# A change to a kernel

A Trainium2 kernel in raw Bass. Each change is traced through the code before it is run; then its result is given, and at the end why.

## The inputs

From the reference program:

~~~python
D_MODEL = 1024
BATCH = 1
SEQ = 256
DEPTH = 1
NSA_WIDTH = D_MODEL // 2
POOL_WIDTH = D_MODEL // 4
SGU_WIDTH = D_MODEL // 4
MIX_WIDTH = NSA_WIDTH + POOL_WIDTH + SGU_WIDTH
NSA_HEADS = 8
NSA_KV_GROUPS = 2
HEADS_PER_GROUP = NSA_HEADS // NSA_KV_GROUPS
HEAD_DIM = NSA_WIDTH // NSA_HEADS
KV_WIDTH = NSA_KV_GROUPS * HEAD_DIM
GATE_WIDTH = NSA_HEADS * 3
CMP_STRIDE = 16
CMP_LEN = 2 * CMP_STRIDE
CMP_HIDDEN = 2 * HEAD_DIM
SEL_BLOCK = 64
SEL_TOPK = 16
N_LOCAL_SEL = 2
SEL_RATIO = SEL_BLOCK // CMP_STRIDE
SEL_AGG = (1.0, 2.0, 2.0, 2.0, 1.0)
FORCE_SCORE = 1e9
WINDOW = 512
Q_BLOCK = 128
REL_BUCKETS = 32
REL_MAX_DIST = 1024
POOL_WINDOWS = (2, 4, 8, 16)
POOL_GROUPS = len(POOL_WINDOWS)
POOL_CH = POOL_WIDTH // POOL_GROUPS
SGU_GROUPS = 4
SGU_CH = SGU_WIDTH // SGU_GROUPS
SGU_CHUNK = 128
IN_WIDTHS = (NSA_WIDTH, KV_WIDTH, KV_WIDTH, KV_WIDTH, KV_WIDTH, KV_WIDTH, KV_WIDTH,
             GATE_WIDTH, POOL_WIDTH, SGU_WIDTH, SGU_WIDTH)
MEM_LEN = 256
def setup_inputs(seed=0):
    out = dict(first_inputs(seed))
    for name, value in second_inputs(seed + 1).items():
        if name != "x":
            out[name + "_2"] = value
    return out
def setup_inputs(seed=0):
    import zlib
    import numpy as np
    out = dict(_drawn_inputs(seed))
    spreads = {}
    factors = {'cmp_b1': 8.0,
     'cmp_b2': 8.0,
     'sgu_norm_b': 8.0,
     'conv_b': 6.864,
     'mlstm_head_norm_w_2': 7.432}
    for name, (base, spread) in spreads.items():
        noise = np.random.default_rng([zlib.crc32(name.encode()), seed]).standard_normal(out[name].shape)
        drawn = base * np.exp(spread * noise) if base else spread * noise
        out[name] = __import__('jax').numpy.asarray(drawn.astype(out[name].dtype))
    for name, factor in factors.items():
        out[name] = (out[name] * factor).astype(out[name].dtype)
    return out
~~~

## The kernel

This version passes the check below. Parts that the changes do not touch are left out, as marked.

~~~python
from contextlib import ExitStack
import concourse.bass as bass
from concourse import mybir
F32 = mybir.dt.float32
F32R = mybir.dt.float32r
ALU = mybir.AluOpType
ACT = mybir.ActivationFunctionType
AX = mybir.AxisListType
P = 128
S = 256
META = 16
T = META + S
D = 1024
KT = D // P
HEADS, GROUPS, HD = 8, 2, 64
NCMP = 15
CSTRIDE = 16
CMP_FIRST = P // CSTRIDE - 1
FFN_TILES = 22
E_TILES = 16
# ... lines 21 to 25 left out
STRIPS = 4
STRIP = P // STRIPS
SLOTS = 4
# ... lines 29 to 33 left out
CHUNK = {}
NCHUNKS = 0
for _name, _n in _LAYOUT:
    CHUNK[_name] = NCHUNKS
    NCHUNKS += _n
_TILES = dict(sgu_v=1, cmp=1, vsw=1, sgu_mix=1, pool_mix=2, mv=2, mv2=2, down=8, conv_out=8, lout=2)
TILE = {}
_t = 0
for _name, _n in _LAYOUT:
    TILE[_name] = _t
# ... lines 44 to 55 left out
NORM_X, NORM_MEM, NORM_MIX, NORM_X1, NORM_MEMOUT, NORM_X2, NORM_FFN, NORM_H0, NORM_H1, NORM_FINAL = range(10)
PRE_X, PRE_H1 = range(2)
RAW_X1, RAW_X2, RAW_H0, RAW_H1 = range(4)
ACT_MEM = 4
ACT_FFN = ACT_MEM + MEM_HEADS
# ... lines 61 to 67 stand in the diff
def span(k, w):
    return slice(k * w, (k + 1) * w) if isinstance(k, int) else bass.ds(k * w, w)
class Chain:
    def __init__(self, eng, sem):
        self.eng, self.sem, self.count = eng, sem, 0
        self.earlier = 0
    def begin_round(self, i, notes):
        self.earlier, self.body_end = notes * i, self.count + notes
    def end_rounds(self, rounds, notes):
        assert self.count == self.body_end
        self.earlier, self.count = 0, self.count + notes * (rounds - 1)
# ... lines 79 to 84 left out
    def link(self, ins):
        self.note(ins)
        self.wait()
def build(nc, weights, x_in, mem_in, meta_in, params, final_gain, rel_bias, onehot, out, bias_rows):
    with ExitStack() as ctx:
        def sb(name, shape, dt=F32):
            return ctx.enter_context(nc.sbuf_tensor(name, shape, dt))
        def sem(name):
            return ctx.enter_context(nc.semaphore(name))
# ... lines 94 to 96 left out
        w_hi = sb("w_hi", [P, SLOTS, D], F32R)
        w_lo = sb("w_lo", [P, SLOTS, D], F32R)
        XR = sb("XR", [P, KT, T])
        XH = sb("XH", [P, KT, T], F32R)
# ... lines 101 to 103 left out
        AH = sb("AH", [P, E_TILES * T], F32R)
        AL = sb("AL", [P, E_TILES * T], F32R)
        cst = sb("cst", [P, NCOLS])
        ident = sb("ident", [P, P])
        ones_d = sb("ones_d", [P, P])
# ... lines 109 to 111 left out
        SQ = sb("SQ", [P, KT, T])
        root = sb("root", [P, T // STRIPS])
        rstd = sb("rstd", [P, T])
        root_m = sb("root_m", [P, T])
        rstd_m = sb("rstd_m", [P, T])
        rb = sb("rb", [33, HEADS])
# ... lines 118 to 120 left out
        def col(name, i=0, w=1):
            return cst[:, COL[name] + i:COL[name] + i + w]
# ... lines 123 to 134 left out
        bias = ar(0, HEADS, S)
# ... lines 136 to 155 left out
        KTm = ar(8448, KT, S)
        VM = ar(0, KT, 2, P)
        hot = ar(10496, 512)
        vec = ar(11008, 512)
        stats = ar(11520, 2, 6)
        mv = ar(11532, 2, 2)
# ... lines 162 to 167 left out
        SS = sb("SS", [P, T])
        pick = sb("pick", [P, STRIPS])
        final_row = ar(3584, D)
        scaled = ar(0, 2, 512)
# ... lines 172 to 189 left out
        Ut = ar(1536, 2, S)
        cT = ar(0, T)
        CX = ar(512, T + 2)
        SZ = ar(1024, T)
        ZZ = ar(1536, T)
        Yc = ar(2048, T)
        Fc = ar(2560, T)
        rstd2 = ar(3072, T)
        lk = yv.rearrange("p (a b) -> p a b", a=KT)
        lq = sqv[:, 0:2048].rearrange("p (a b) -> p a b", a=KT)
# ... lines 200 to 222 left out
        ACC = [psum("acc0", 512), psum("acc1", 512)]
        SC = psum("scores", 1024)
# ... lines 225 to 232 stand in the diff
            sem("rf_zero"), sem("sum_ready"), sem("cmp_hidden"), sem("cmp_copied"), sem("rest_pool"))
# ... lines 234 to 236 left out
        hi_ready, lo_ready, chunk_done = sem("hi_ready"), sem("lo_ready"), sem("chunk_done")
        evacuated = [sem("evacuated0"), sem("evacuated1")]
        consts_ready = sem("consts_ready")
# ... lines 240 to 246 stand in the diff
        mem_normed, mem_hi, mem_lo = sem("mem_normed"), sem("mem_hi"), sem("mem_lo")
        rstd_ready = sem("rstd_ready")
        y_ready, x_updated = sem("y_ready"), sem("x_updated")
        act_ready, act_hi, act_lo = sem("act_ready"), sem("act_hi"), sem("act_lo")
        bias_vec, bias_copied = sem("bias_vec"), sem("bias_copied")
# ... lines 252 to 276 left out
            [sem("final_ready0"), sem("final_ready1")])
# ... lines 278 to 283 stand in the diff
            eng.wait_ge(chunk_done, n + 1 + 4 * i)
        def freed(ins, t):
            ins.then_inc(evacuated[t % 2], 1)
        def wait_y(eng, update):
# ... lines 288 to 295 left out
        def raw_parts(lo):
            return (lambda k: XH[:, k, lo:T]), (lambda k: XL[:, k, lo:T])
        def l_in(part, lo):
            return lambda k: part[:, (8 + k) * T + lo:(9 + k) * T]
# ... lines 300 to 337 left out
        def _(pool):
            chain = Chain(pool, pool_steps)
            def sum_squares(ready, lo):
                ready(0)
                for m in range(1, KT - 1):
                    ready(m)
                    ins = nc.gpsimd.tensor_tensor(SS[:, lo:T], SQ[:, 0, lo:T] if m == 1 else SS[:, lo:T], SQ[:, m, lo:T], ALU.add)
# ... lines 345 to 354 stand in the diff
                    nc.gpsimd.tensor_tensor(l(k), SQ[:, k, lo:T], h(k).bitcast(F32), ALU.subtract).then_inc(rest_pool, 1)
            nc.gpsimd.memset(ones_d[:, :], 1.0 / D).then_inc(consts_ready, 1)
# ... lines 357 to 361 left out
            nc.gpsimd.affine_select(out=pick[:, :], in_=pick[:, :], compare_op=ALU.not_equal, fill=1.0, base=0,
                                    pattern=[[-STRIP, STRIPS]], channel_multiplier=1).then_inc(consts_ready, 1)
            nc.gpsimd.affine_select(out=ident[:, :], in_=ident[:, :], compare_op=ALU.not_equal, fill=1.0, base=0,
                                    pattern=[[-1, P]], channel_multiplier=1).then_inc(consts_ready, 1)
            nc.gpsimd.affine_select(out=sel[:, :, :], in_=sel[:, :, :], compare_op=ALU.not_equal, fill=1.0, base=0,
# ... lines 367 to 380 stand in the diff
            nc.gpsimd.memset(Sc[:, 0, :, CMP_FIRST:NCMP], MASKED).then_inc(sc_masked, 1)
# ... lines 382 to 407 left out
            for update, name in enumerate(("w_out", "mo", "down")):
                if name == "down":
                    def ffn_pool(p, i, hidden, rest):
# ... lines 411 to 414 left out
                        nc.gpsimd.tensor_tensor(rest, Ft[:, p % 2, :], hidden.bitcast(F32), ALU.subtract).then_inc(act_lo, 1)
                    with pool.Fori(0, 8) as i:
                        for p in (0, 1):
                            ffn_pool(p, i, a_hi(p + 2 * i), a_lo(p + 2 * i))
# ... lines 419 to 425 stand in the diff
            sum_squares(lambda m: pool.wait_ge(sq_ready, SQ_H1 + m + 1), 0)
            rest(PRE_H1, 0, l_in(AH, 0), l_in(AL, 0))
# ... lines 428 to 442 left out
        def _(act):
            chain = Chain(act, act_steps)
            def hi(n, i=0):
                act.wait_ge(weights_loaded[n % SLOTS], 16 * (n // SLOTS + 1) + 16 * i)
                if n >= SLOTS:
                    act.wait_ge(chunk_done, n - SLOTS + 1 + 4 * i)
                nc.scalar.activation(w_hi[:, n % SLOTS, :], raw[:, n % SLOTS, :], ACT.Copy).then_inc(hi_ready, 1)
            def ahead(n, i=0):
                if n + AHEAD < NCHUNKS:
# ... lines 452 to 479 stand in the diff
                if m == KT - 1:
                    wait_chunk(act, n)
                    nc.scalar.activation(SQ[:, m, META:T], acc(t)[:, 0:S], ACT.Square).then_inc(last_sq, 1)
# ... lines 483 to 498 left out
            for k in range(KT):
                to_hi(PRE_X, META, raw_parts(META)[0], k)
            hi(3)
            act.wait_ge(bias_vec, 1)
            nc.scalar.activation(vec[0:HEADS, :], OB[0][0:HEADS, :], ACT.Copy).then_inc(bias_copied, 1)
            n, t = CHUNK["kc"], TILE["kc"]
            wait_chunk(act, n)
            for g in range(GROUPS):
                src = acc(t)[g * HD:(g + 1) * HD, 0:S]
                chain.note(nc.scalar.activation(KC2[0:HD, 0, g, :], src, ACT.Copy))
# ... lines 509 to 515 left out
            nc.scalar.activation(KTm[:, :, :], mem_raw, ACT.Square).then_inc(mem_sq, 1)
            ahead(CHUNK["vsw"])
# ... lines 518 to 525 stand in the diff
                n, t = CHUNK["q"] + j, TILE["q"] + j
                ahead(n)
# ... lines 528 to 533 stand in the diff
                    for r in range(4):
                        nc.scalar.activation(hc[:, :, r, 0:NCMP], OB[0][:, 0:32].rearrange("p (g c) -> p g c", g=2)[:, :, 0:NCMP],
                                             ACT.Gelu_apprx_tanh, bias=col("cmp_b1", 1)).then_inc(cmp_copied, 1)
# ... lines 537 to 612 left out
            def v_act(name, q):
                n, t = CHUNK[name] + 2 * q, TILE[name] + q
                wait_chunk(act, n + 1)
# ... lines 616 to 631 stand in the diff
# ... lines 632 to 670 left out
            for m in range(KT):
                n, t = CHUNK["mo"] + m, TILE["mo"] + m
# ... lines 673 to 687 stand in the diff
                    if hidden is not None:
                        (ffn_gelu, ffn_hidden)[v](p - 1, i, hidden)
# ... lines 690 to 703 left out
            for m in range(KT):
                n, t = CHUNK["down"] + 3 * m, TILE["down"] + m
                for c in range(3):
# ... lines 707 to 727 stand in the diff
# ... lines 728 to 730 left out
                nc.scalar.activation(XH[:, m, :], XR[:, m, :], ACT.Copy, scale=col("g_mlstm", m)).then_inc(raw_hi, 1)
# ... lines 732 to 813 left out
            for b in range(2):
                chain.link(square_half(2 + b))
                act.wait_ge(half_based, 1)
                nc.scalar.activation(small[:, 46 + b:47 + b], small[:, 42 + b:43 + b], ACT.Sqrt, bias=small[:, 44 + b:45 + b],
                                     scale=1.0 / D).then_inc(final_root, 1)
            for b in range(2):
                act.wait_ge(final_rstd, b + 1)
# ... lines 821 to 843 stand in the diff
                sum_strips(SS[:, T - w:T], w, True, False)
                last_ready()
                sum_strips(SQ[:, KT - 1, T - w:T], w, False, True).then_inc(stat_ready, 1)
            def stat_y(e, count):
                stat_sum(e, count, lambda: pe.wait_ge(last_sq, count), S)
# ... lines 849 to 861 stand in the diff
                    if between and j == KT // 2:
# ... lines 863 to 872 stand in the diff
# ... lines 873 to 886 left out
            def xh(k):
                return XH[:, k, META:T]
            def xl(k):
                return XL[:, k, META:T]
            def xha(k):
# ... lines 892 to 899 stand in the diff
            pe.wait_ge(rel_loaded, 32)
            nc.tensor.matmul(OB[0][0:HEADS, :], rb[:, :], hot[0:33, :], start=True, stop=True).then_inc(bias_vec, 1)
# ... lines 902 to 914 stand in the diff
                begin(n + 1, t, c == 0)
                o = acc(t)[0:64, 0:S].rearrange("p (r c) -> p r c", r=2)
                for k in range(KT):
                    j, cols = KT * c + k, slice(k * P, (k + 1) * P)
                    rows = slice(2048 + 64 * j, 2048 + 64 * (j + 1))
                    nc.tensor.matmul(o, AH[:, rows], slots(w_hi, n, cols), start=(j == 0), stop=False)
# ... lines 921 to 927 stand in the diff
            nc.tensor.transpose(OB[1][:, 0:32], ch[0:32, 0:P], ident[0:32, 0:32])
            nc.tensor.transpose(OB[0][:, 0:32], ch[32:64, P:S], ident[32:64, 32:64]).then_inc(cmp_hidden, 1)
            for j in range(1, 3):
                chunk(CHUNK["q"] + j, TILE["q"] + j, xh, xl, S)
# ... lines 932 to 941 left out
# ... lines 942 to 948 stand in the diff
# ... lines 949 to 1063 left out
            def raw_ready(u):
                return lambda k: pe.wait_ge(raw_lo, 8 * u + k + 1)
# ... lines 1066 to 1085 left out
            def m_pv(h):
# ... lines 1087 to 1091 left out
                for v in range(2):
                    for m in range(2):
# ... lines 1094 to 1104 stand in the diff
                    m_qk(1)
# ... lines 1106 to 1120 left out
            for m in range(KT):
                chunk(CHUNK["mo"] + m, TILE["mo"] + m, a_hi, a_lo, S,
                      ready=(lambda k: pe.wait_ge(act_lo, ACT_MEM + k // 2 + 1)) if m == 0 else None)
            stat_y(NORM_MEMOUT, 2)
# ... lines 1125 to 1139 stand in the diff
                          nk=min(8, FFN_TILES - 8 * c), total=FFN_TILES,
                          ready=(lambda k: pe.wait_ge(act_lo, ACT_FFN + k + 1)) if m == 0 else None)
            stat_y(NORM_FFN, 3)
# ... lines 1143 to 1157 stand in the diff
                          k0=8 * c, total=E_TILES, ready=(lambda k: pe.wait_ge(act_lo, ACT_CONV + k + 1)) if m == 0 else None)
            chunk(CHUNK["lgates"], TILE["lgates"], xha, xla, T, ready=raw_ready(RAW_H1))
            stat_sum(NORM_H1, 4, lambda: pe.wait_ge(sq_ready, SQ_H1 + KT), T)
# ... lines 1161 to 1167 stand in the diff
                        last = nc.tensor.transpose(OB[0][0:w, 4 * s:4 * s + 4], gA[0:LHEADS, lo:lo + w], ident[0:LHEADS, 0:LHEADS])
# ... lines 1169 to 1263 left out
        def _(dve):
# ... lines 1265 to 1270 left out
            def ahead(n, i=0):
                if n + AHEAD < NCHUNKS:
                    lo(n + AHEAD, i)
            def invert_root(e, w):
# ... lines 1275 to 1318 stand in the diff
            V.memset(rb[32:33, :], MASKED).then_inc(consts_ready, 1)
            V.memset(small[:, 158:159], EPS).then_inc(consts_ready, 1)
            lo(0)
# ... lines 1322 to 1328 stand in the diff
            ahead(CHUNK["kc"])
# ... lines 1330 to 1371 left out
# ... lines 1372 to 1382 stand in the diff
            dve.wait_ge(kc_zero, 1)
# ... lines 1384 to 1395 left out
            chain.wait()
# ... lines 1397 to 1402 stand in the diff
                if k < KT - 1:
# ... lines 1404 to 1538 left out
                V.tensor_tensor(a_lo(6 + j), vg[:, j, :], a_hi(6 + j).bitcast(F32), ALU.subtract).then_inc(mix_lo, 1)
# ... lines 1540 to 1550 stand in the diff
                V.tensor_reduce(small[:, 16 + 2 * h:18 + 2 * h], SC[:, (h % 2) * 512:(h % 2) * 512 + 512].rearrange("p (b m) -> p b m", b=2),
# ... lines 1552 to 1584 left out
            m_lo(3)
# ... lines 1586 to 1591 stand in the diff
            def ffn_dve(p, i, first=False):
                for v in range(2):
                    n, t = CHUNK["up"] + 2 * p + v, TILE["up"] + 2 * p + v
# ... lines 1595 to 1606 stand in the diff
                chain.link(V.scalar_tensor_tensor(out=dst[:, 1:S], in0=Ut[:, v, 0:S - 1], scalar=taps[:, span(p + 2 * i, 1), 4 * v + 1],
                                                  in1=dst[:, 1:S], op0=ALU.mult, op1=ALU.add))
                V.scalar_tensor_tensor(out=dst[:, 2:S], in0=Ut[:, v, 0:S - 2], scalar=taps[:, span(p + 2 * i, 1), 4 * v],
                                       in1=dst[:, 2:S], op0=ALU.mult, op1=ALU.add).then_inc(u_tapped, 1)
# ... lines 1611 to 1618 left out
            ffn_taps(FFN_TILES - 1, 1, 0)
# ... lines 1620 to 1658 stand in the diff
# ... lines 1659 to 1808 left out
    q, kc, vc, ks, vs, kw, vw, gt, pin, u, v = np.split(w, np.cumsum([512] + [128] * 6 + [24, 256, 256]), axis=1)
# ... lines 1810 to 1817 left out
    mv = lin(a["w_mv"][0])
    parts += lin(a["w_mk"][0]) + lin(a["w_out"][0]) + pairs_of("mv", mv[0:4]) + lin(a["w_mq"][0]) + pairs_of("mv2", mv[4:8])
    parts += lin(a["w_mo"][0])
    up = a["w_up"][0]
# ... lines 1822 to 1829 left out
    lq, lk, lv, lo, lz, lg = np.split(a["mlstm_in_w_2"][0], [1024, 2048, 4096, 6144, 8192], axis=1)
# ... lines 1831 to 1905 left out
~~~

## The check

Each version is built for the chip and then run in the instruction-level simulator with its race detector on. The run must end, and the outputs must be finite and agree with the reference within bounds. A version can fail by a data race, a semaphore race, a deadlock, NaN or inf, wrong values, a read of memory that it has not written, or a refusal by the build. The simulator fills memory that was never written with NaN and refuses most reads of bytes that still belong to an earlier tile. The race detector takes semaphore waits and drains, with what follows from them, as order. Queue order serves between TensorE's matmuls and transposes, except in the row-tile case below; on another engine it does not order a compute instruction's write after an earlier compute instruction's read, whatever the distance. It also counts as data races, when nothing orders them, two engines on one PSUM bank and 32-partition quadrant, reads included; two matmuls from different row tiles of one tiling mode into one bank and quadrant; and two Pool instructions in which different Q7 cores both read or both write the same 16 partitions, the cores being counted from each operand's start partition. A wait on an engine's compute instruction covers its earlier compute instructions. Most reads of SBUF or PSUM bytes last written under another tensor's name are refused, padding included.

## Change 1, to the kernel above

~~~diff
--- before.py
+++ after.py
@@ -61,7 +61,7 @@
 ACT_CONV = ACT_FFN + FFN_TILES
 ACT_LSTM = ACT_CONV + E_TILES
 SQ_H1, SQ_FINAL = 32, 40
-WARM, WARM_SPREAD = 7, 20
+WARM, WARM_SPREAD = 4, 10
 WARM_START, WARM_X = 10, 12
 L_KEYS = ((P, 0, 0), (P, P - META, S), (META, S - META, 2 * S - P + META))
 L_PROBS = 2 * S - P + 2 * META
@@ -225,8 +225,8 @@
         PTB = psum("turned", 1024)
         OB = [psum("outs0", 512), psum("outs1", 512)]
         spread_at = P
-        def spread(w):
-            return OB[1][:, spread_at:spread_at + w]
+        def spread(w, bank=OB[1]):
+            return bank[:, spread_at:spread_at + w]
         x_loaded = [sem("x_loaded0"), sem("x_loaded1")]
         meta_loaded, mem_loaded, params_loaded, gains_loaded = sem("meta_loaded"), sem("mem_loaded"), sem("params_loaded"), sem("gains_loaded")
         rf_zero, sum_ready, cmp_hidden, cmp_copied, rest_pool = (
@@ -240,7 +240,7 @@
         sgu_masked = sem("sgu_masked")
         sq_ready, stat_ready, root_ready = sem("sq_ready"), sem("stat_ready"), sem("root_ready")
         inverted, rstd_spread = sem("inverted"), sem("rstd_spread")
-        mem_sq, last_sq, mem_summed, pair_summed, l_summed = sem("mem_sq"), sem("last_sq"), sem("mem_summed"), sem("pair_summed"), sem("l_summed")
+        mem_sq, last_sq, l_summed, mem_rstd = sem("mem_sq"), sem("last_sq"), sem("l_summed"), sem("mem_rstd")
         raw_hi, raw_lo, squared_rstd, u_tapped = sem("raw_hi"), sem("raw_lo"), sem("squared_rstd"), sem("u_tapped")
         c_conv, c_scaled = sem("c_conv"), sem("c_scaled")
         normed, normed_hi, normed_lo = sem("normed"), sem("normed_hi"), sem("normed_lo")
@@ -278,6 +278,10 @@
         vec_steps, act_steps, pool_steps = sem("vec_steps"), sem("act_steps"), sem("pool_steps")
         def acc(t):
             return ACC[t % 2]
+        def up_acc(r):
+            return acc(TILE["up"] + r)[:, span(r // 2, S)]
+        def conv_acc(r):
+            return acc(TILE["conv_in"] + r)[:, 0:T] if r < 2 else SC[:, (r - 2) * 512:(r - 2) * 512 + T]
         def wait_evacuated(eng, t, i=0):
             eng.wait_ge(evacuated[t % 2], t // 2 + 1 + 2 * i)
         def wait_chunk(eng, n, i=0):
@@ -345,10 +349,6 @@
                     if m < KT - 2:
                         chain.link(ins)
                 ins.then_inc(sum_ready, 1)
-            def sum_pairs(count, lo):
-                for k in range(0, KT, 2):
-                    pool.wait_ge(sq_ready, 8 * count + k + 2)
-                    nc.gpsimd.tensor_tensor(SQ[:, k, lo:T], SQ[:, k, lo:T], SQ[:, k + 1, lo:T], ALU.add).then_inc(pair_summed, 1)
             def rest(pre, lo, h, l):
                 for k in range(1, KT, 2):
                     pool.wait_ge(normed_hi, 8 * pre + k + 1)
@@ -367,14 +367,6 @@
                                     pattern=[[-1, LHEADS], [0, P]], channel_multiplier=1).then_inc(consts_ready, 1)
             pool.wait_ge(consts_ready, 8)
             nc.gpsimd.memset(AR[:, 2048:3072], 0.0).then_inc(rf_zero, 1)
-            sum_pairs(0, META)
-            rest(PRE_X, META, *raw_parts(META))
-            pool.wait_ge(mem_sq, 1)
-            for half in (4, 2, 1):
-                ins = nc.gpsimd.tensor_tensor(KTm[:, 0:half, :], KTm[:, 0:half, :], KTm[:, half:2 * half, :], ALU.add)
-                if half > 1:
-                    chain.link(ins)
-            ins.then_inc(mem_summed, 1)
             nc.gpsimd.memset(hc[:, :, :, :], 0.0).then_inc(hc_zero, 1)
             nc.gpsimd.memset(VX[:, :, :, :], 0.0).then_inc(vx_zero, 1)
             nc.gpsimd.memset(kcmp[:, :, :, :], 0.0).then_inc(kc_zero, 1)
@@ -419,7 +411,6 @@
                     for p in range(16, FFN_TILES):
                         ffn_pool(p, 0, ffn_hi(p), ffn_lo(p))
                 sum_squares(lambda m: wait_evacuated(pool, TILE[name] + m), META)
-                sum_pairs(update + 1, 0 if name == "down" else META)
             with pool.Fori(0, E_TILES) as i:
                 pool.wait_ge(c_conv, i + 1)
                 nc.gpsimd.tensor_tensor(Yc, Yc, rstd[:, :], ALU.mult).then_inc(c_scaled, 1)
@@ -452,28 +443,25 @@
                     hi(n + AHEAD, i)
             def load_root():
                 nc.scalar.activation(small[:, 157:158], eps_col, ACT.Sqrt)
-            def take_root(e, w, loaded=False):
+            def take_root(e, w, loaded=False, stat=OB[1]):
                 if not loaded:
                     load_root()
                 act.wait_ge(stat_ready, e + 1)
-                nc.scalar.activation(root[:, 0:w // STRIPS], OB[1][:, 0:w // STRIPS], ACT.Sqrt, bias=eps_col).then_inc(root_ready, 1)
+                nc.scalar.activation(root[:, 0:w // STRIPS], stat[:, 0:w // STRIPS], ACT.Sqrt, bias=eps_col).then_inc(root_ready, 1)
             def keep_rstd(e, w):
-                act.wait_ge(rstd_spread, max(e, 1))
+                act.wait_ge(rstd_spread, e + 1)
                 nc.scalar.activation(rstd[:, T - w:T], spread(w), ACT.Copy).then_inc(rstd_ready, 1)
             def to_hi(pre, lo, dst, k):
                 act.wait_ge(normed, 8 * pre + k + 1)
                 nc.scalar.activation(dst(k), SQ[:, k, lo:T], ACT.Copy).then_inc(normed_hi, 1)
-            def wait_x(update, k):
-                act.wait_ge(x_updated, KT // 2 * update + k // 2 + 1)
-            def raw_to_hi(lo, u, gain):
-                dst = raw_parts(lo)[0]
-                for k in range(KT):
-                    wait_x(u, k)
-                    nc.scalar.activation(dst(k), XR[:, k, lo:T], ACT.Copy, scale=col(gain, k)).then_inc(raw_hi, 1)
-            def square_x(lo, update):
+            def to_hi_and_square(lo, u, gain, fill=None):
                 for k in range(0, KT, 2):
-                    wait_x(update, k + 1)
+                    act.wait_ge(x_updated, KT // 2 * u + k // 2 + 1)
+                    for j in (k, k + 1):
+                        nc.scalar.activation(XH[:, j, lo:T], XR[:, j, lo:T], ACT.Copy, scale=col(gain, j)).then_inc(raw_hi, 1)
                     nc.scalar.activation(SQ[:, k:k + 2, lo:T], XR[:, k:k + 2, lo:T], ACT.Square).then_inc(sq_ready, 2)
+                    if fill:
+                        fill(k // 2)
             def to_y(t, m, gain, n):
                 if m == KT // 2:
                     load_root()
@@ -518,8 +506,7 @@
             ahead(CHUNK["vsw"] + 1)
             ahead(CHUNK["ks"])
             ahead(CHUNK["kw"])
-            act.wait_ge(stat_ready, NORM_MEM + 1)
-            nc.scalar.activation(root_m[:, 0:S], PTB[:, 0:S], ACT.Sqrt, bias=eps_col).then_inc(root_ready, 1)
+            take_root(NORM_MEM, S, loaded=True, stat=PTB)
             for c in range(4):
                 ahead(CHUNK["cmp"] + c)
             for j in range(4):
@@ -528,6 +515,8 @@
                 wait_chunk(act, n)
                 freed(nc.scalar.mul(qT[:, j, :], acc(t)[:, 0:S], HD ** -0.5), t)
                 if j == 0:
+                    act.wait_ge(rstd_spread, NORM_MEM + 1)
+                    nc.scalar.activation(rstd_m[:, 0:S], spread(S, PTB), ACT.Copy).then_inc(mem_rstd, 1)
                     act.wait_ge(cmp_hidden, 1)
                     nc.scalar.activation(hk, OB[1][:, 0:32], ACT.Gelu_apprx_tanh, bias=col("cmp_b1", 0)).then_inc(cmp_copied, 1)
                     act.wait_ge(hc_zero, 1)
@@ -616,16 +605,18 @@
                 h = q + (2 if name == "mv2" else 0)
                 freed(nc.scalar.activation(VM[:, 2 * h:2 * h + 2, :, :].rearrange("p r b c -> p b r c"),
                                            acc(t)[:, :].rearrange("p (b r c) -> p b r c", b=2, r=2), ACT.Copy), t)
+            take_root(NORM_MIX, S, loaded=True)
             ahead(CHUNK["mv"])
-            take_root(NORM_MIX, S, loaded=True)
-            ahead(CHUNK["mv"] + 1)
-            raw_to_hi(META, RAW_X1, "g_mem_pre")
-            v_act("mv", 0)
+            def mv_fill(q):
+                if q == 1:
+                    ahead(CHUNK["mv"] + 1)
+                if q == 2:
+                    v_act("mv", 0)
+            to_hi_and_square(META, 0, "g_mem_pre", mv_fill)
             ahead(CHUNK["mv"] + 2)
-            square_x(META, 0)
+            take_root(NORM_X1, S, loaded=True)
             v_act("mv", 1)
             ahead(CHUNK["mv"] + 3)
-            take_root(NORM_X1, S)
             keep_rstd(NORM_X1, S)
             def m_exp(h):
                 act.wait_ge(m_max, h + 1)
@@ -673,15 +664,17 @@
                 ahead(n)
                 to_y(t, m, "g_mem_post", n)
             take_root(NORM_MEMOUT, S, loaded=True)
-            raw_to_hi(META, RAW_X2, "g_ffn_pre")
-            square_x(META, 1)
-            take_root(NORM_X2, S)
+            ahead(CHUNK["up"])
+            to_hi_and_square(META, 1, "g_ffn_pre")
+            ahead(CHUNK["up"] + 1)
+            take_root(NORM_X2, S, loaded=True)
             keep_rstd(NORM_X2, S)
             taps = col("ffn_conv", 0, 176).rearrange("p (a b) -> p a b", b=8)
             def ffn_act(p, i, hidden):
                 for v in range(2):
                     n, t = CHUNK["up"] + 2 * p + v, TILE["up"] + 2 * p + v
-                    ahead(n, i)
+                    if hidden is not None:
+                        ahead(n, i)
                     wait_evacuated(act, t, i)
                     nc.scalar.activation((Gt, Vt)[v][:, p % 2, :], Ut[:, v, :], ACT.Identity, bias=taps[:, span(p + 2 * i, 1), 4 * v + 3],
                                          scale=taps[:, span(p + 2 * i, 1), 4 * v + 2]).then_inc(f_init, 1)
@@ -707,21 +700,23 @@
                     ahead(n + c)
                 to_y(t, m, "g_ffn_post", n + 2)
             take_root(NORM_FFN, S, loaded=True)
+            ahead(CHUNK["conv_in"])
             act.wait_ge(meta_loaded, 16)
-            raw_to_hi(0, RAW_H0, "g_conv")
-            square_x(0, 2)
-            take_root(NORM_H0, T)
+            to_hi_and_square(0, 2, "g_conv")
+            ahead(CHUNK["conv_in"] + 1)
+            take_root(NORM_H0, T, loaded=True)
             keep_rstd(NORM_H0, T)
-            def conv_act(i):
+            def conv_act(i, first=False):
                 n, t = CHUNK["conv_in"], TILE["conv_in"]
-                for c in range(3):
+                for c in range(2 if first else 0, 3):
                     ahead(n + c, i)
                 wait_evacuated(act, t + 2, i)
                 nc.scalar.activation(SZ, ZZ, ACT.Sigmoid).then_inc(c_sig, 1)
                 ahead(n + 3, i)
                 wait_evacuated(act, t + 3, i)
                 nc.scalar.activation(a_hi(i, T), Fc, ACT.Copy).then_inc(act_hi, 1)
-            with act.Fori(0, E_TILES) as i:
+            conv_act(0, first=True)
+            with act.Fori(1, E_TILES) as i:
                 conv_act(i)
             for m in range(KT):
                 n, t = CHUNK["conv_out"] + 2 * m, TILE["conv_out"] + m
@@ -821,23 +816,24 @@
                 nc.scalar.activation(final[:, b, 0:512], scaled[:, b, :], ACT.Copy, scale=small[:, 48 + b:49 + b]).then_inc(final_ready[b], 1)
         @block.tensor
         def _(pe):
-            def sum_strips(src, w, start, stop):
+            def sum_strips(src, w, start, stop, bank=OB[1]):
                 w //= STRIPS
                 for r in range(STRIPS):
-                    last = nc.tensor.matmul(OB[1][r * STRIP:(r + 1) * STRIP, 0:w], ones_d[:, 0:STRIP], src[:, r * w:(r + 1) * w],
+                    last = nc.tensor.matmul(bank[r * STRIP:(r + 1) * STRIP, 0:w], ones_d[:, 0:STRIP], src[:, r * w:(r + 1) * w],
                                             start=start, stop=stop)
                 return last
-            def spread_rstd(e, w):
-                pe.wait_ge(inverted, max(e, 1))
+            def spread_rstd(e, w, bank=OB[1]):
+                pe.wait_ge(inverted, e + 1)
                 w //= STRIPS
                 for r in range(STRIPS):
-                    last = nc.tensor.matmul(OB[1][:, spread_at + r * w:spread_at + (r + 1) * w], pick[:, r:r + 1].to_broadcast([P, P]),
+                    last = nc.tensor.matmul(bank[:, spread_at + r * w:spread_at + (r + 1) * w], pick[:, r:r + 1].to_broadcast([P, P]),
                                             root[:, 0:w], start=True, stop=True)
                 last.then_inc(rstd_spread, 1)
             def stat_x(e, count, w):
-                for k in range(0, KT, 2):
-                    pe.wait_ge(pair_summed, 4 * count + k // 2 + 1)
-                    last = sum_strips(SQ[:, k, T - w:T], w, k == 0, k == KT - 2)
+                for k in range(KT):
+                    if k % 2 == 0:
+                        pe.wait_ge(sq_ready, KT * count + k + 2)
+                    last = sum_strips(SQ[:, k, T - w:T], w, k == 0, k == KT - 1)
                 last.then_inc(stat_ready, 1)
             def stat_sum(e, count, last_ready, w):
                 pe.wait_ge(sum_ready, count)
@@ -849,13 +845,28 @@
             def keep_warm(products):
                 for _ in range(products):
                     nc.tensor.matmul(SC[:, 0:P], ones_d[:, :], ident[:, :], start=True, stop=True)
-            def begin(n, t, first, i=0):
+            def begin(n, t, first, i=0, depth=2):
                 pe.wait_ge(lo_ready, n + 1 + 4 * i)
                 if first and t >= 2:
-                    pe.wait_ge(evacuated[t % 2], t // 2 + 2 * i)
-            def chunk(n, t, xh, xl, w, i=0, k0=0, nk=KT, total=KT, ready=None, order=None, between=None):
-                begin(n, t, k0 == 0, i)
+                    pe.wait_ge(evacuated[t % 2], t // 2 - depth // 2 + 1 + 2 * i)
+            def three(o, n, j, h, l, start, stop):
                 s = n % SLOTS
+                wh, wl = w_hi[:, s, j * P:(j + 1) * P], w_lo[:, s, j * P:(j + 1) * P]
+                nc.tensor.matmul(o, wh, h, start=start, stop=False)
+                nc.tensor.matmul(o, wh, l, start=False, stop=False)
+                return nc.tensor.matmul(o, wl, h, start=False, stop=stop)
+            def side_by_side(n, t, o, xh, xl, ready):
+                for c in range(2):
+                    begin(n + c, t + c, True)
+                for k in range(KT):
+                    ready(k)
+                    for c in range(2):
+                        last = three(o(c), n + c, k, xh(k), xl(k), k == 0, k == KT - 1)
+                        if k == KT - 1:
+                            last.then_inc(chunk_done, 1)
+            def chunk(n, t, xh, xl, w, i=0, k0=0, nk=KT, total=KT, ready=None, order=None, between=None, o=None, depth=2):
+                begin(n, t, k0 == 0, i, depth)
+                o = acc(t)[:, 0:w] if o is None else o
                 order = order or range(k0, k0 + nk)
                 for k in order:
                     j = k - k0
@@ -863,10 +874,7 @@
                         between()
                     if ready:
                         ready(k)
-                    wh, wl = w_hi[:, s, j * P:(j + 1) * P], w_lo[:, s, j * P:(j + 1) * P]
-                    nc.tensor.matmul(acc(t)[:, 0:w], wh, xh(k), start=(k0 == 0 and k == order[0]), stop=False)
-                    nc.tensor.matmul(acc(t)[:, 0:w], wh, xl(k), start=False, stop=False)
-                    last = nc.tensor.matmul(acc(t)[:, 0:w], wl, xh(k), start=False, stop=(k0 + nk == total and k == order[-1]))
+                    last = three(o, n, j, xh(k), xl(k), k0 == 0 and k == order[0], k0 + nk == total and k == order[-1])
                 last.then_inc(chunk_done, 1)
             def slots(part, n, cols):
                 a, b = sorted((n % SLOTS, (n + 1) % SLOTS))
@@ -892,8 +900,13 @@
                 return XH[:, k, :]
             def xla(k):
                 return XL[:, k, :]
-            def pre_ready(pre):
-                return lambda k: pe.wait_ge((normed_lo, rest_pool)[k % 2], 4 * pre + k // 2 + 1)
+            def x_ready(k):
+                pe.wait_ge(normed_lo, k + 1)
+            def h1_ready(k):
+                if k % 2 == 0:
+                    pe.wait_ge(normed_lo, KT + k // 2 + 1)
+                else:
+                    pe.wait_ge(rest_pool, k // 2 + 1)
             pe.wait_ge(consts_ready, 8)
             keep_warm(WARM_START)
             stat_x(NORM_X, 0, S)
@@ -902,13 +915,15 @@
             keep_warm(WARM_X)
             spread_rstd(NORM_X, S)
             keep_warm(WARM_X)
-            chunk(CHUNK["kc"], TILE["kc"], xh, xl, S, ready=pre_ready(PRE_X))
+            chunk(CHUNK["kc"], TILE["kc"], xh, xl, S, ready=x_ready)
             chunk(CHUNK["vc"], TILE["vc"], xh, xl, S)
             pair_tokens(CHUNK["vsw"], TILE["vsw"], xh, xl)
             chunk(CHUNK["ks"], TILE["ks"], xh, xl, S)
             chunk(CHUNK["kw"], TILE["kw"], xh, xl, S)
-            pe.wait_ge(mem_summed, 1)
-            nc.tensor.matmul(PTB[:, 0:S], ones_d[:, :], KTm[:, 0, :], start=True, stop=True).then_inc(stat_ready, 1)
+            pe.wait_ge(mem_sq, 1)
+            for k in range(KT):
+                last = sum_strips(KTm[:, k, :], S, k == 0, k == KT - 1, PTB)
+            last.then_inc(stat_ready, 1)
             pe.wait_ge(cmp_in, 2)
             for c in range(2):
                 n, t = CHUNK["cmp"] + 2 * c, TILE["cmp"]
@@ -921,7 +936,7 @@
                     nc.tensor.matmul(o, AL[:, rows], slots(w_hi, n, cols), start=False, stop=False)
                     last = nc.tensor.matmul(o, AH[:, rows], slots(w_lo, n, cols), start=False, stop=(j == 15))
                 last.then_inc(chunk_done, 2)
-            chunk(CHUNK["q"], TILE["q"], xh, xl, S)
+            chunk(CHUNK["q"], TILE["q"], xh, xl, S, between=lambda: spread_rstd(NORM_MEM, S, PTB))
             wait_evacuated(pe, TILE["cmp"])
             pe.wait_ge(root_ready, 1)
             pe.wait_ge(bias_copied, 1)
@@ -942,7 +957,7 @@
             chunk(CHUNK["q"] + 3, TILE["q"] + 3, xh, xl, S)
             chunk(CHUNK["gates"], TILE["gates"], xh, xl, S)
             pe.wait_ge(cmp_kv, 2)
-            pe.wait_ge(root_ready, 2)
+            pe.wait_ge(mem_rstd, 1)
             for j in range(4):
                 wait_evacuated(pe, TILE["q"] + j)
                 for b in range(2):
@@ -1094,11 +1109,10 @@
                         last = nc.tensor.matmul(OB[h % 2][:, v * S:(v + 1) * S], VM[:, 2 * h + v, m, :], PTm[:, h % 2, m, :],
                                                 start=(m == 0), stop=(m == 1))
                 last.then_inc(m_outs, 1)
+            stat_x(NORM_X1, 1, S)
             for m in range(KT):
                 chunk(CHUNK["mq"] + m, TILE["mq"] + m, xh, xl, S, ready=raw_ready(RAW_X1) if m == 0 else None,
-                      between=(lambda: spread_rstd(NORM_X1, S)) if m == 1 else None)
-                if m == 0:
-                    stat_x(NORM_X1, 1, S)
+                      between=(lambda: spread_rstd(NORM_X1, S)) if m == 0 else None)
                 if m == 2:
                     m_qk(0)
                 if m == 4:
@@ -1125,15 +1139,14 @@
             keep_warm(WARM)
             spread_rstd(NORM_MEMOUT, S)
             keep_warm(WARM_SPREAD)
-            def ffn_pe(i, first=False):
+            def ffn_pe(i, r, between=None):
+                chunk(CHUNK["up"] + r, TILE["up"] + r, xh, xl, S, i=i, o=up_acc(r), depth=4, between=between)
+            side_by_side(CHUNK["up"], TILE["up"], up_acc, xh, xl, raw_ready(RAW_X2))
+            ffn_pe(0, 2, lambda: stat_x(NORM_X2, 2, S))
+            ffn_pe(0, 3, lambda: spread_rstd(NORM_X2, S))
+            with pe.Fori(1, FFN_TILES // 2) as i:
                 for r in range(4):
-                    chunk(CHUNK["up"] + r, TILE["up"] + r, xh, xl, S, i=i, ready=raw_ready(RAW_X2) if first and r == 0 else None,
-                          between=(lambda: spread_rstd(NORM_X2, S)) if first and r == 1 else None)
-                    if first and r == 0:
-                        stat_x(NORM_X2, 2, S)
-            ffn_pe(0, True)
-            with pe.Fori(1, FFN_TILES // 2) as i:
-                ffn_pe(i)
+                    ffn_pe(i, r)
             for m in range(KT):
                 for c in range(3):
                     chunk(CHUNK["down"] + 3 * m + c, TILE["down"] + m, ffn_hi, ffn_lo, S, k0=8 * c,
@@ -1143,15 +1156,14 @@
             keep_warm(WARM)
             spread_rstd(NORM_FFN, S)
             keep_warm(WARM_SPREAD)
-            def conv_pe(i, first=False):
+            def conv_pe(i, r, between=None):
+                chunk(CHUNK["conv_in"] + r, TILE["conv_in"] + r, xha, xla, T, i=i, o=conv_acc(r), depth=4, between=between)
+            side_by_side(CHUNK["conv_in"], TILE["conv_in"], conv_acc, xha, xla, raw_ready(RAW_H0))
+            conv_pe(0, 2, lambda: stat_x(NORM_H0, 3, T))
+            conv_pe(0, 3, lambda: spread_rstd(NORM_H0, T))
+            with pe.Fori(1, E_TILES) as i:
                 for r in range(4):
-                    chunk(CHUNK["conv_in"] + r, TILE["conv_in"] + r, xha, xla, T, i=i, ready=raw_ready(RAW_H0) if first and r == 0 else None,
-                          between=(lambda: spread_rstd(NORM_H0, T)) if first and r == 1 else None)
-                    if first and r == 0:
-                        stat_x(NORM_H0, 3, T)
-            conv_pe(0, True)
-            with pe.Fori(1, E_TILES) as i:
-                conv_pe(i)
+                    conv_pe(i, r)
             for m in range(KT):
                 for c in range(2):
                     chunk(CHUNK["conv_out"] + 2 * m + c, TILE["conv_out"] + m, lambda k: a_hi(k, T), lambda k: a_lo(k, T), T,
@@ -1161,7 +1173,7 @@
             for m in range(KT):
                 chunk(CHUNK["lk"] + m, TILE["lk"] + m, xha, xla, T, between=(lambda: spread_rstd(NORM_H1, T)) if m == 0 else None)
             for m in range(KT):
-                chunk(CHUNK["lq"] + m, TILE["lq"] + m, l_in(AH, META), l_in(AL, META), S, ready=pre_ready(PRE_H1) if m == 0 else None)
+                chunk(CHUNK["lq"] + m, TILE["lq"] + m, l_in(AH, META), l_in(AL, META), S, ready=h1_ready if m == 0 else None)
                 if m == 5:
                     pe.wait_ge(g_rows, 3)
                     for s, (lo, w) in enumerate(((0, P), (P, P), (2 * P, META))):
@@ -1275,44 +1287,40 @@
                 dve.wait_ge(root_ready, e + 1)
                 V.reciprocal(root[:, 0:w // STRIPS], root[:, 0:w // STRIPS]).then_inc(inverted, 1)
             def wait_spread(e):
-                dve.wait_ge(rstd_spread, max(e, 1))
+                dve.wait_ge(rstd_spread, e + 1)
             def apply_norm(pre, gain, a, r, h, l, k):
                 if k < KT:
                     V.scalar_tensor_tensor(out=SQ[:, k, a:T], in0=XR[:, k, a:T], scalar=col(gain, k), in1=r,
                                            op0=ALU.mult, op1=ALU.mult).then_inc(normed, 1)
                 k -= 2
-                if k >= 0 and k % 2 == 0:
+                if k >= 0 and (pre == PRE_X or k % 2 == 0):
                     dve.wait_ge(normed_hi, 8 * pre + k + 1)
                     V.tensor_tensor(l(k), SQ[:, k, a:T], h(k).bitcast(F32), ALU.subtract).then_inc(normed_lo, 1)
             def raw_rest(u, gain, a, k):
                 dve.wait_ge(raw_hi, 8 * u + k + 1)
                 V.scalar_tensor_tensor(out=XL[:, k, a:T], in0=XR[:, k, a:T], scalar=col(gain, k),
                                        in1=XH[:, k, a:T].bitcast(F32), op0=ALU.mult, op1=ALU.subtract).then_inc(raw_lo, 1)
-            def post_norm(e, update, gain, a, between=None):
+            def post_norm(e, update, gain, a, first=None, between=None):
                 invert_root(e, S)
+                if first:
+                    first()
                 wait_y(dve, update)
                 wait_spread(e)
                 scaled = chain.count
                 def scale(k):
                     chain.note(V.tensor_tensor(Y[:, k:k + 2, META:T], Y[:, k:k + 2, META:T],
                                                spread(S).unsqueeze(1).to_broadcast([P, 2, S]), ALU.mult))
-                def rest(k):
-                    raw_rest(update, gain, a, k)
-                    raw_rest(update, gain, a, k + 1)
                 scale(0)
-                scale(2)
                 add(0, update, scaled)
-                scale(4)
-                add(2, update, scaled)
-                rest(0)
-                scale(6)
-                add(4, update, scaled)
-                rest(2)
-                add(6, update, scaled)
+                for k in range(2, KT, 2):
+                    scale(k)
+                    raw_rest(update, gain, a, k - 2)
+                    raw_rest(update, gain, a, k - 1)
+                    add(k, update, scaled)
                 if between:
                     between()
-                rest(4)
-                rest(6)
+                raw_rest(update, gain, a, KT - 2)
+                raw_rest(update, gain, a, KT - 1)
             def add(k, update, scaled):
                 dve.wait_ge(vec_steps, scaled + k // 2 + 1)
                 V.tensor_tensor(XR[:, k:k + 2, META:T], XR[:, k:k + 2, META:T], Y[:, k:k + 2, META:T], ALU.add).then_inc(x_updated, 1)
@@ -1322,7 +1330,7 @@
             dve.wait_ge(gains_loaded, 16)
             invert_root(NORM_X, S)
             wait_spread(NORM_X)
-            for k in range(KT + 1):
+            for k in range(KT + 2):
                 apply_norm(PRE_X, "g_mix_pre", META, spread(S), *raw_parts(META), k)
             lo(1)
             lo(2)
@@ -1372,11 +1380,10 @@
             ahead(n)
             ahead(n + 1)
             ahead(n + 2)
+            invert_root(NORM_MEM, S)
             wait_chunk(dve, n + 3)
             freed(V.tensor_copy(ch[0:64, :], acc(t)[0:64, 0:S]), t)
             ahead(n + 3)
-            dve.wait_ge(root_ready, 2)
-            chain.link(V.reciprocal(rstd_m[:, 0:S], root_m[:, 0:S]))
             for j in range(2):
                 ahead(CHUNK["q"] + j)
             dve.wait_ge(cmp_out, 1)
@@ -1397,6 +1404,7 @@
             last.then_inc(cmp_kv, 2)
             ahead(CHUNK["q"] + 2)
             ahead(CHUNK["q"] + 3)
+            dve.wait_ge(mem_rstd, 1)
             for k in range(KT):
                 last = V.scalar_tensor_tensor(out=mem_raw[:, k, :], in0=mem_raw[:, k, :], scalar=col("g_mem_kv", k),
                                               in1=rstd_m[:, 0:S], op0=ALU.mult, op1=ALU.mult)
@@ -1540,11 +1548,10 @@
             out_lo(3)
             for m in range(KT):
                 ahead(CHUNK["w_out"] + m)
-            ahead(CHUNK["mv"])
-            post_norm(NORM_MIX, 0, "g_mem_pre", META, lambda: ahead(CHUNK["mv"] + 1))
-            for c in range(2, 4):
-                ahead(CHUNK["mv"] + c)
+            post_norm(NORM_MIX, 0, "g_mem_pre", META, lambda: ahead(CHUNK["mv"]), lambda: ahead(CHUNK["mv"] + 1))
+            ahead(CHUNK["mv"] + 2)
             invert_root(NORM_X1, S)
+            ahead(CHUNK["mv"] + 3)
             wait_rstd(dve, NORM_X1)
             def m_maximum(h):
                 dve.wait_ge(m_scores, h + 1)
@@ -1586,6 +1593,8 @@
             for m in range(KT):
                 ahead(CHUNK["mo"] + m)
             post_norm(NORM_MEMOUT, 1, "g_ffn_pre", META)
+            ahead(CHUNK["up"])
+            ahead(CHUNK["up"] + 1)
             invert_root(NORM_X2, S)
             wait_rstd(dve, NORM_X2)
             taps = col("ffn_conv", 0, 176).rearrange("p (a b) -> p a b", b=8)
@@ -1595,12 +1604,13 @@
                     wait_chunk(dve, n, i)
                     if not first:
                         dve.wait_ge(u_tapped, 2 * p + v - 1 + 4 * i)
-                    freed(V.tensor_tensor(Ut[:, v, :], acc(t)[:, 0:S], rstd[:, META:T], ALU.mult), t)
+                    freed(V.tensor_tensor(Ut[:, v, :], up_acc((2 * p + v) % 4), rstd[:, META:T], ALU.mult), t)
                     if v:
                         ffn_taps(p, 0, i)
                     elif not first:
                         ffn_taps(p - 1, 1, i)
-                    ahead(n, i)
+                    if not first:
+                        ahead(n, i)
             def ffn_taps(p, v, i):
                 dst = (Gt, Vt)[v][:, p % 2, :]
                 dve.wait_ge(f_init, 2 * p + v + 1 + 4 * i)
@@ -1620,39 +1630,45 @@
             for c in range(24):
                 ahead(CHUNK["down"] + c)
             post_norm(NORM_FFN, 2, "g_conv", 0)
+            ahead(CHUNK["conv_in"])
+            ahead(CHUNK["conv_in"] + 1)
             invert_root(NORM_H0, T)
             wait_rstd(dve, NORM_H0)
             V.tensor_tensor(rstd2, rstd[:, :], rstd[:, :], ALU.mult).then_inc(squared_rstd, 1)
             ctaps = col("conv_taps", 0, 48).rearrange("p (a b) -> p a b", b=3)
             chain.link(V.memset(CX[:, 0:2], 0.0))
             base_hi = ACT_CONV
-            def conv_dve(i):
+            def conv_dve(i, first=False):
                 n, t = CHUNK["conv_in"], TILE["conv_in"]
                 wait_chunk(dve, n, i)
-                freed(V.tensor_tensor(cT, acc(t)[:, 0:T], rstd2, ALU.mult), t)
-                ahead(n, i)
+                freed(V.tensor_tensor(cT, conv_acc(0), rstd2, ALU.mult), t)
+                if not first:
+                    ahead(n, i)
                 wait_chunk(dve, n + 1, i)
                 wait_evacuated(dve, t, i)
-                freed(V.tensor_tensor(CX[:, 2:T + 2], acc(t + 1)[:, 0:T], cT, ALU.mult), t + 1)
+                freed(V.tensor_tensor(CX[:, 2:T + 2], conv_acc(1), cT, ALU.mult), t + 1)
                 wait_evacuated(dve, t + 1, i)
                 chain.link(V.tensor_scalar(Yc, CX[:, 2:T + 2], ctaps[:, span(i, 1), 2], None, ALU.mult))
                 chain.link(V.scalar_tensor_tensor(out=Yc, in0=CX[:, 1:T + 1], scalar=ctaps[:, span(i, 1), 1], in1=Yc, op0=ALU.mult, op1=ALU.add))
                 V.scalar_tensor_tensor(out=Yc, in0=CX[:, 0:T], scalar=ctaps[:, span(i, 1), 0], in1=Yc, op0=ALU.mult, op1=ALU.add).then_inc(c_conv, 1)
-                ahead(n + 1, i)
+                if not first:
+                    ahead(n + 1, i)
                 wait_chunk(dve, n + 2, i)
-                freed(V.tensor_tensor(ZZ, acc(t + 2)[:, 0:T], rstd[:, :], ALU.mult), t + 2)
+                freed(V.tensor_tensor(ZZ, conv_acc(2), rstd[:, :], ALU.mult), t + 2)
                 ahead(n + 2, i)
                 dve.wait_ge(c_sig, 1 + i)
                 chain.link(V.tensor_tensor(ZZ, ZZ, SZ, ALU.mult))
                 dve.wait_ge(c_scaled, 1 + i)
                 chain.link(V.tensor_tensor(Yc, Yc, ZZ, ALU.mult))
                 wait_chunk(dve, n + 3, i)
-                freed(V.tensor_tensor(Fc, acc(t + 3)[:, 0:T], Yc, ALU.mult), t + 3)
+                freed(V.tensor_tensor(Fc, conv_acc(3), Yc, ALU.mult), t + 3)
                 ahead(n + 3, i)
                 dve.wait_ge(act_hi, base_hi + 1 + i)
                 V.tensor_tensor(a_lo(i, T), Fc, a_hi(i, T).bitcast(F32), ALU.subtract).then_inc(act_lo, 1)
             dve.wait_ge(squared_rstd, 1)
-            with dve.Fori(0, E_TILES) as i:
+            conv_dve(0, first=True)
+            chain.count -= 4
+            with dve.Fori(1, E_TILES) as i:
                 chain.begin_round(i, 4)
                 conv_dve(i)
             chain.end_rounds(E_TILES, 4)
~~~

### Trace

1. The hunks in order.
 - WARM and WARM_SPREAD shrink. `spread` takes a bank. `pair_summed` and `mem_summed` go; `mem_rstd` comes.
 - `up_acc` and `conv_acc` are new PSUM views. Pool loses `sum_pairs`, `rest(PRE_X)` and the memory sum.
 - Act: `take_root` gets `stat`, `keep_rstd` waits e+1, `to_hi_and_square` merges two loops, the memory root goes to `root`, `rstd_m` is copied from PTB, and weight `ahead` calls move.
 - PE: strips into a bank, `stat_x` over 8 tiles, `begin` with depth, `three`, `side_by_side`, and new orders in up and conv.
 - DVE: memory `invert_root`, `post_norm` order, moved `ahead` calls, and `chain.count -= 4`.

2. Norm numbering. NORM_X=0, NORM_MEM=1, NORM_MIX=2. Before, memory raised `stat_ready` and `root_ready` but not `inverted` or `rstd_spread`, hence `max(e, 1)`. Now `invert_root(NORM_MEM, S)` and `spread_rstd(NORM_MEM, S, PTB)` raise both, so e+1 is 2 for memory and 3 for NORM_MIX. The counts agree, provided unseen callers use the helpers.

3. `root` is shared by NORM_X and NORM_MEM. Act writes `root[:, 0:64]` for memory after `stat_ready` 2. PE raises that after its NORM_X spread matmuls, which read `root`, in PE order. DVE's reciprocal of NORM_X precedes PE's wait on `inverted` 1. Closed. NORM_MIX's write follows PE's memory spread likewise.

4. PTB: the stat is in columns 0:64 and the spread in 128:384 of its first bank. Act reads the stat, then DVE inverts, then PE writes the spread, ordered through `root_ready` and `inverted`. Each of the four spread matmuls has `start=True` on disjoint columns with one product each, so cleared bits cost nothing. Strips lie on 32-partition column tiles, one row tile (K=128), as OB[1] did. Later PE writes to PTB come after `mem_rstd`: "pe.wait_ge(mem_rstd, 1)" stands before the gates/q loop where `root_ready` 2 stood. An earlier use of PTB between would sit in left-out lines 932 to 941, between the q chunks; no guess there.

5. Could the memory spread deadlock? PE at q0's `between` (j=4) waits for `inverted` 2. DVE `invert_root(NORM_MEM)` comes before "wait_chunk(dve, n + 3)", after three `ahead` calls for cmp, and waits for `root_ready` 2. Act `take_root` runs after the `ahead` of kw and waits for `stat_ready` 2, which PE posts before cmp; PE needs `mem_sq`, posted by Act before. DVE's three `ahead` calls need `hi_ready`, which Act gives in its cmp `ahead` calls, after take_root. No cycle. Act then reads `spread(S, PTB)` at j==0 after chunk q0; PE next waits, before the transposes that raise `cmp_hidden`, for items that depend on DVE/Act earlier. Act's wait `rstd_spread` 2 precedes `cmp_hidden`, already posted inside q0. Closed. The old `pe.wait_ge(root_ready, 1)` remains for OB[1]; the cmp transposes write OB[1][:,0:32] after Act read the stat there. DVE's reads of `spread(S)` in OB[1] end before kc's last `normed_lo`, which PE saw.

6. `mem_raw` and `rstd_m`: DVE waits `mem_rstd` 1 before use. `KTm` squares are only read by PE now; its later writers come in left-out lines after these. PE's reads complete before `stat_ready` 2, which Act and DVE pass transitively. `loaded=True` requires only a table preference, and the compiler inserts loads; harmless.

7. The `normed_lo` counts: PRE_X raises eight (k=0..9 in `KT + 2`), `x_ready` waits k+1. PRE_H1 raises four, `h1_ready` waits 8+k/2+1 for even and `rest_pool` k//2+1 for odd: before, rest_pool reached 4 for X then 8; now only H1 raises it. Fine. Is the H1 loop `KT + 1` still enough? For H1 k runs to 8, k-2=6. Fine. `rest` on Pool for H1 waits `normed_hi` 8+k+1, unchanged. A left-out reader of `normed_lo` or `rest_pool` cannot be judged.

8. SQ lifetime. Act's `to_hi_and_square` writes SQ pairs after `x_updated`. For the update, Pool's `sum_squares` read SQ, and PE strips read SS and SQ[7] before `stat_ready`, which precedes `root_ready`, `inverted`, x_updated. Closed. `sq_ready`: stat_x(count) waits 8·count+k+2. NORM_X, count 0, in order. NORM_H0 reaches 32 = `SQ_H1`. Pool's `sum_squares` of H1 waits SQ_H1+m+1, and its write to SS follows earlier PE reads. Previously Pool's `sum_pairs` came after; SS reuse across updates: the next `sum_squares` writes SS after `wait_evacuated` on w_out, mo or down tiles, produced by PE chunks after the earlier stat. Closed. SQ itself is overwritten by `to_y` squares in the next update, after PE chunks that follow stat_x (it now precedes mq). Closed.

9. The mv region. PE now runs `stat_x(NORM_X1, 1, S)` before mq, waiting all squares. Act in `to_hi_and_square` fill: q=1 `ahead(mv+1)`, q=2 `v_act("mv", 0)`, which needs chunk mv+1 done. PE order around mv is left out (lines 949–1063), but the mv chunks precede mq with the stat after m_pv's definition. `ahead(mv+1)` on Act waits for chunk_done and weights only. DVE in post_norm does `ahead(mv)` after invert_root, and `ahead(mv+1)` after all adds, before the last rests. Act's `hi` of mv+1+AHEAD is prepared earlier. AHEAD is left out; with SLOTS 4 it is at most 3. PE needs `lo_ready` for mv chunks 0 and 1, produced AHEAD earlier at w_out. Act's v_act(0) before squaring pair 3: mv chunk 1 depends on DVE's earlier `ahead`. No cycle.

10. `up` with AHEAD. side_by_side begins both 0 and 1, waiting `lo_ready` n+2, so chunk up+1 must be resident without chunk up done. Slots are four, so fine. DVE's `ahead(up)` and `ahead(up+1)` wait on `hi_ready`, and Act's `ahead(up+1)` on chunk_done of up+1+AHEAD-4. If AHEAD is 2 this is a chunk ending before up; if 3, it is chunk `up`. Act issues that after `to_hi_and_square`, and PE's side_by_side needs raw_lo, all posted by post_norm before DVE's `ahead(up)`. No cycle. Next chunk 2 contains stat_x, chunk 3 spread: PE chunk 3 needs inverted, DVE `invert_root(NORM_X2)` after `ahead(up+1)`, needing Act's hi and `take_root` after its stat. Fine. If chunk 2 and 3 need weights lo(up+2), lo(up+3): with AHEAD 2, those come from `ahead(up)` and `ahead(up+1)`, before invert_root. Good.

11. Evacuation depth. `up_acc(r)` puts r=0,2 in ACC[0] halves and r=1,3 in ACC[1], if TILE["up"] is even. PE fills r=2 in ACC[0] while DVE reads r=0 from the same bank? `begin` depth 4 waits `t//2 - 2 + 1`, i.e. one less than the old wait. For r=2, t=T+2: evacuated ≥ T/2, met when tile T-2 is freed; tile T may still be unread. The old wait, depth 2, was T/2+1. So PE writes columns 256:512 of ACC[0] while DVE reads `up_acc(0)`, columns 0:256 of the same bank, all four quadrants.

12. Is anything else ordering them? In round 0, DVE's first read of up_acc(0) follows `wait_rstd(dve, NORM_X2)`, which needs the spread inside PE's chunk 3. Chunk 3's second half (k≥4) writes ACC[1] while DVE reads ACC[0]; chunk 2 is done. Then DVE reads r=1 in ACC[1] after `wait_chunk(n+1)`, an old value, and after `rstd_ready`; PE's second half of chunk 3 (12 products) into ACC[1] is not ordered before it. `wait_chunk` for v=1, p=0 is chunk up+1 only. In round 1, r=0 into ACC[0] waits only tile T+0's evacuation, while DVE reads r=2 from ACC[0] half 1. That is one bank and the same quadrants, two engines, with no order.

13. Another concern: `three` with start on r=2 clears the bank's bits while half 0 is complete, so values survive. For conv, `conv_acc(2)` and `(3)` sit in separate SC banks, so four banks make depth 4 sound; only `up` shares banks. In the conv peel, `chain.count -= 4` with begin_round(i from 1): round notes 4·i give the earlier base. Consistent. Could the bank tenancy be unequal halves? `span(r // 2, S)` is 256 fp32 = 1 KiB, and a bank is 2 KiB; both halves lie in one bank, and psum("acc0", 512) is one bank.

14. Weighing. The Trainium skill's PSUM page states that a TensorE write and a VectorE read in one bank and quadrant collide even at disjoint columns. The check counts that as a data race. The first unordered pair comes in the up loop: chunk 3's tail into ACC[1] against DVE's read of `up_acc(1)`, and again each round. The order is missing whatever the timing, so the race detector is forecast to report it.

Verdict before the run: it fails with a data race (chance of passing: 7 in 100).

### Result

The version failed with a data race.

~~~text
PsumBankConflict: PSUM bank conflict (core 0): PE WRITE(outs1) and the earlier DVE READ(outs1) both use PSUM bank 7, partitions 0-31, and nothing orders them: the earlier instruction is DVE instruction #236 and engine PE is only synchronized with DVE instructions through #227.
Prior Instruction I-8047 : DVE TensorTensor out=[dt.float32@Y_set+1648:[[2176, 128], [272, 2], [1, 256]]] in=[dt.float32@Y_set+1648:[[2176, 128], [272, 2], [1, 256]], dt.float32@outs1_set+128:[[512, 128], [0, 2], [1, 256]]] op=AluOpType.mult  update:S[vec_steps]++1
Current Instruction I-3184 :  PE Matmult wait:S[sq_ready]>=10 out=[dt.float32@outs1_set:[[512, 32], [1, 64]]] in=[dt.float32@SQ_set+16:[[2176, 128], [1, 64]], dt.float32@ones_d_set:[[128, 128], [1, 32]]] start_tensor_calc=True stop_tensor_calc=False tile_size=(128, 32) tile_position=(0, 0) 
~~~

## Trying a fix

PE's first strip of `stat_x(NORM_X1, 1, S)` waits `sq_ready` 10 and writes `outs1`, OB[1], bank 7. DVE #236 is `scale(6)` of `post_norm`: its Y offset 1648 is 6·272+16, and it reads `spread(S)` in that bank. `sq_ready` 10 follows only `add(0)`, which now precedes `scale(2)`, so PE is ordered through #227 alone. The change moved `stat_x` ahead of the mq chunk whose `raw_ready` covered every scale. PE must wait for the last add, `x_updated` 4; the later `stat_x` calls follow all of `raw_lo`.

The same slip stands in `up_acc`, as steps 11 and 12 found: depth 4 waits for tile t-4, while tile t-2 shares its bank. Four tiles need four banks, as `conv_acc` has.

~~~diff
--- before.py
+++ after.py
@@ -280,5 +280,5 @@
             return ACC[t % 2]
         def up_acc(r):
-            return acc(TILE["up"] + r)[:, span(r // 2, S)]
+            return acc(TILE["up"] + r)[:, 0:S] if r < 2 else SC[:, (r - 2) * 512:(r - 2) * 512 + S]
         def conv_acc(r):
             return acc(TILE["conv_in"] + r)[:, 0:T] if r < 2 else SC[:, (r - 2) * 512:(r - 2) * 512 + T]
@@ -1110,4 +1110,5 @@
                                                 start=(m == 0), stop=(m == 1))
                 last.then_inc(m_outs, 1)
+            pe.wait_ge(x_updated, KT // 2)
             stat_x(NORM_X1, 1, S)
             for m in range(KT):
~~~

The fourth add follows all four scales on DVE, so OB[1] is free when the strips start. `stat_x` already needed `sq_ready` 16, which rests on that add, so no new cycle arises. With SC holding up tiles 2 and 3, each bank's previous tile is t-4; `keep_warm` already wrote SC there, after its attention readers. The left-out ordering around mv and unseen uses of SC, PTB or `normed_lo` remain the risk. Chance of passing: 77 in 100.

The patched version passed the check.

The run confirms the forecast pass; the patched version was not run on a chip. The patch cures the reported fault but gives up the overlap of the first strips with `scale(2)` to `scale(6)`. The `up_acc` hunk was not tested alone. In the forecast, "`keep_warm` already wrote SC there" is false for the second bank: `keep_warm` writes `SC[:, 0:P]`, while tile 3 uses columns 512:768. The printed waits order that bank's attention readers: `side_by_side` waits for `raw_lo` 16, which DVE raises after its own score reads and after `raw_hi` 16 from Act.

## Why change 1 failed

The deciding rule is that two engines may not use one PSUM bank and quadrant without order, even at disjoint columns; the Trainium skill's PSUM page reports wrong reads and `PSUM_COLLISION` for it. Before the change, mq chunk 0 stood before the strips and waited through `raw_ready(RAW_X1)` for `raw_lo` 8, which DVE raised after the last scale. A chip could read wrong values if the accesses overlap in time.

The trace in hindsight. The forecast of a data race was right, but by another cause. Step 9 saw the moved `stat_x` and never asked which bank it writes. Its "waiting all squares" holds only for the last strips: the first strips wait for `sq_ready` 10, not 16. Step 14's "The first unordered pair comes in the up loop" is false: the NORM_X1 strips in OB[1] come earlier.

The second fault, of steps 11 and 12, follows from the printed lines: up tiles r and r+2 share a bank, and depth 4 waits for one evacuation less. No run shows it alone; the patched version puts r = 2 and 3 in SC.

Steps 4, 7 and 9 rested partly on left-out lines, step 10 on a guessed AHEAD.

To carry over. When a PSUM write is moved ahead of other work on its engine, check which semaphore waits of that work kept the bank free, and compare the waits that now precede the first write with the last read or write of that bank and quadrant by another engine, at any columns.
